# Rescheduling of the per-layer-embedding projection columns across the three phase tails, with the matching weight plan, prefetch settings and PE warm-up

A Trainium2 kernel in Tile, reviewed for correctness before it was run.

## The reference

~~~python
import math
import jax, jax.numpy as jnp
from jax import lax
import numpy as np
D_MODEL = 2048
BATCH = 1
SEQ = 256
DEPTH = 1
DEC_BATCH = 8
DEC_SEQ = 1
PAST_LEN = 2048
PAGE_SIZE = 128
D_MIX = 2 * D_MODEL
D_CONV_GRP = D_MIX // 4
D_SSM = D_MIX - D_CONV_GRP
HEAD_DIM = 64
N_SSM_HEADS = D_SSM // HEAD_DIM
N_SSM_GROUPS = 8
HEADS_PER_GROUP = N_SSM_HEADS // N_SSM_GROUPS
D_STATE = 128
SSM_CONV_W = 4
CONV_MOD_W = 31
CHUNK = 128
D_XBC = D_SSM + 2 * N_SSM_GROUPS * D_STATE
D_IN_PROJ = 2 * D_CONV_GRP + D_SSM + D_XBC + N_SSM_HEADS
D_FF = 5632
PLE_DIM = 256
EPS = 1e-6
kernel_name = "hymba_conformer_ssd_macaron_step"
def rmsnorm(x, g):
    xf = x.astype(jnp.float32)
    y = xf * lax.rsqrt(jnp.mean(xf * xf, axis=-1, keepdims=True) + EPS)
    return (y * g.astype(jnp.float32)).astype(x.dtype)
def layernorm(x, g, b):
    xf = x.astype(jnp.float32)
    mu = jnp.mean(xf, axis=-1, keepdims=True)
    xc = xf - mu
    y = xc * lax.rsqrt(jnp.mean(xc * xc, axis=-1, keepdims=True) + EPS)
    return (y * g.astype(jnp.float32) + b.astype(jnp.float32)).astype(x.dtype)
def swiglu(x, wg, wu, wd):
    return (jax.nn.silu(x @ wg) * (x @ wu)) @ wd
def causal_dwconv(x, buf, w, b):
    k = w.shape[0]
    xp = jnp.concatenate([buf.astype(x.dtype), x], axis=1)
    out = lax.conv_general_dilated(
        xp, w.astype(x.dtype)[:, None, :], window_strides=(1,), padding='VALID',
        dimension_numbers=('NWC', 'WIO', 'NWC'), feature_group_count=x.shape[-1])
    new_buf = xp[:, xp.shape[1] - (k - 1):]
    return out + b.astype(x.dtype), new_buf
def ssd(x, dt, a, bm, cm, d_skip, h0):
    b_, l = x.shape[0], x.shape[1]
    q = min(CHUNK, l)
    pad = (-l) % q
    if pad:
        padw = lambda t: jnp.pad(t, [(0, 0), (0, pad)] + [(0, 0)] * (t.ndim - 2))
        x, dt, bm, cm = padw(x), padw(dt), padw(bm), padw(cm)
    c = (l + pad) // q
    xc = x.reshape(b_, c, q, N_SSM_GROUPS, HEADS_PER_GROUP, HEAD_DIM)
    dtc = dt.reshape(b_, c, q, N_SSM_GROUPS, HEADS_PER_GROUP)
    bc = bm.reshape(b_, c, q, N_SSM_GROUPS, D_STATE)
    cc = cm.reshape(b_, c, q, N_SSM_GROUPS, D_STATE)
    a_cs = jnp.cumsum(dtc * a, axis=2)
    xdt = xc * dtc[..., None]
    idx = jnp.arange(q)
    mask = (idx[:, None] >= idx[None, :])[None, None, :, :, None, None]
    seg = a_cs[:, :, :, None] - a_cs[:, :, None, :]
    decay_ls = jnp.where(mask, jnp.exp(jnp.where(mask, seg, 0.0)), 0.0)
    cb = jnp.einsum('bclgn,bcsgn->bclsg', cc, bc)
    y_diag = jnp.einsum('bclsg,bclsgr,bcsgrp->bclgrp', cb, decay_ls, xdt)
    decay_to_end = jnp.exp(a_cs[:, :, -1:] - a_cs)
    chunk_states = jnp.einsum('bcsgn,bcsgr,bcsgrp->bcgrpn', bc, decay_to_end, xdt)
    chunk_decay = jnp.exp(a_cs[:, :, -1])
    def step(h, inp):
        dec, s = inp
        return h * dec[..., None, None] + s, h
    h_final, h_prev = lax.scan(step, h0, (jnp.moveaxis(chunk_decay, 1, 0),
                                          jnp.moveaxis(chunk_states, 1, 0)))
    h_prev = jnp.moveaxis(h_prev, 0, 1)
    y_off = jnp.einsum('bclgn,bcgrpn,bclgr->bclgrp', cc, h_prev, jnp.exp(a_cs))
    y = y_diag + y_off + d_skip[..., None] * xc
    y = y.reshape(b_, c * q, N_SSM_GROUPS, HEADS_PER_GROUP, HEAD_DIM)[:, :l]
    return y, h_final
def token_mixer(u, conv_buf, xbc_buf, h0, w_in, conv_mod_w, conv_mod_b, conv_mod_ln_g,
                conv_mod_ln_b, ssm_conv_w, ssm_conv_b, dt_bias, a_log, d_skip, ssm_norm_g, w_out):
    f32 = jnp.float32
    b_, l, _ = u.shape
    proj = u @ w_in
    s1 = D_CONV_GRP
    s2 = 2 * D_CONV_GRP
    s3 = s2 + D_SSM
    s4 = s3 + D_XBC
    glu_a, glu_b, z, xbc, dt_raw = jnp.split(proj, [s1, s2, s3, s4], axis=-1)
    v = glu_a * jax.nn.sigmoid(glu_b)
    v, new_conv_buf = causal_dwconv(v, conv_buf, conv_mod_w, conv_mod_b)
    v = jax.nn.silu(layernorm(v, conv_mod_ln_g, conv_mod_ln_b))
    xbc, new_xbc_buf = causal_dwconv(xbc, xbc_buf, ssm_conv_w, ssm_conv_b)
    xbc = jax.nn.silu(xbc)
    xs, bm, cm = jnp.split(xbc, [D_SSM, D_SSM + N_SSM_GROUPS * D_STATE], axis=-1)
    xs = xs.astype(f32).reshape(b_, l, N_SSM_GROUPS, HEADS_PER_GROUP, HEAD_DIM)
    bm = bm.astype(f32).reshape(b_, l, N_SSM_GROUPS, D_STATE)
    cm = cm.astype(f32).reshape(b_, l, N_SSM_GROUPS, D_STATE)
    dt = jax.nn.softplus(dt_raw.astype(f32) + dt_bias.astype(f32)).reshape(
        b_, l, N_SSM_GROUPS, HEADS_PER_GROUP)
    a = -jnp.exp(a_log.astype(f32)).reshape(N_SSM_GROUPS, HEADS_PER_GROUP)
    h0r = h0.astype(f32).reshape(b_, N_SSM_GROUPS, HEADS_PER_GROUP, HEAD_DIM, D_STATE)
    y, h_new = ssd(xs, dt, a, bm, cm,
                   d_skip.astype(f32).reshape(N_SSM_GROUPS, HEADS_PER_GROUP), h0r)
    yg = y.reshape(b_, l, D_SSM) * jax.nn.silu(z.astype(f32))
    yg = yg.reshape(b_, l, N_SSM_GROUPS, D_SSM // N_SSM_GROUPS)
    yg = yg * lax.rsqrt(jnp.mean(yg * yg, axis=-1, keepdims=True) + EPS)
    yg = (yg.reshape(b_, l, D_SSM) * ssm_norm_g.astype(f32)).astype(u.dtype)
    out = jnp.concatenate([v, yg], axis=-1) @ w_out
    h_new = h_new.reshape(b_, N_SSM_HEADS, HEAD_DIM, D_STATE)
    return out, new_conv_buf, new_xbc_buf, h_new
def decoder_layer(h, p, conv_buf, xbc_buf, h0,
                  norm_ffn1_pre, w_ffn1_gate, w_ffn1_up, w_ffn1_down, norm_ffn1_post,
                  norm_mix_pre, w_in, conv_mod_w, conv_mod_b, conv_mod_ln_g, conv_mod_ln_b,
                  ssm_conv_w, ssm_conv_b, dt_bias, a_log, d_skip, ssm_norm_g, w_out, norm_mix_post,
                  norm_ffn2_pre, w_ffn2_gate, w_ffn2_up, w_ffn2_down, norm_ffn2_post,
                  norm_ple_pre, w_ple_gate, w_ple_proj, norm_ple_post):
    h = h + 0.5 * rmsnorm(swiglu(rmsnorm(h, norm_ffn1_pre), w_ffn1_gate, w_ffn1_up, w_ffn1_down),
                          norm_ffn1_post)
    mix, cb, xb, hs = token_mixer(rmsnorm(h, norm_mix_pre), conv_buf, xbc_buf, h0, w_in,
                                  conv_mod_w, conv_mod_b, conv_mod_ln_g, conv_mod_ln_b,
                                  ssm_conv_w, ssm_conv_b, dt_bias, a_log, d_skip, ssm_norm_g, w_out)
    h = h + rmsnorm(mix, norm_mix_post)
    h = h + 0.5 * rmsnorm(swiglu(rmsnorm(h, norm_ffn2_pre), w_ffn2_gate, w_ffn2_up, w_ffn2_down),
                          norm_ffn2_post)
    gate = jax.nn.sigmoid(rmsnorm(h, norm_ple_pre) @ w_ple_gate)
    h = h + rmsnorm(gate * (p.astype(h.dtype) @ w_ple_proj), norm_ple_post)
    return h, cb, xb, hs
def setup_inputs(seed: int = 0) -> dict:
    key = jax.random.key(seed)
    ks = iter(jax.random.split(key, 48))
    f32 = jnp.float32
    def nrm(shape, scale):
        return scale * jax.random.normal(next(ks), shape, f32)
    def gain(shape):
        return 1.0 + 0.05 * jax.random.normal(next(ks), shape, f32)
    d = {}
    d['x_prompt'] = nrm((BATCH, SEQ, D_MODEL), 1.0)
    d['x_sample'] = nrm((DEC_BATCH, DEC_SEQ, D_MODEL), 1.0)
    d['state_conv_mod'] = nrm((DEPTH, DEC_BATCH, CONV_MOD_W - 1, D_CONV_GRP), 0.5)
    d['state_ssm_conv'] = nrm((DEPTH, DEC_BATCH, SSM_CONV_W - 1, D_XBC), 1.0)
    d['state_ssm'] = nrm((DEPTH, DEC_BATCH, N_SSM_HEADS, HEAD_DIM, D_STATE), 0.1)
    d['p_prompt'] = nrm((DEPTH, BATCH, SEQ, PLE_DIM), 1.0)
    d['p_sample'] = nrm((DEPTH, DEC_BATCH, DEC_SEQ, PLE_DIM), 1.0)
    d['norm_ffn1_pre'] = gain((DEPTH, D_MODEL))
    d['w_ffn1_gate'] = nrm((DEPTH, D_MODEL, D_FF), D_MODEL ** -0.5)
    d['w_ffn1_up'] = nrm((DEPTH, D_MODEL, D_FF), D_MODEL ** -0.5)
    d['w_ffn1_down'] = nrm((DEPTH, D_FF, D_MODEL), D_FF ** -0.5)
    d['norm_ffn1_post'] = gain((DEPTH, D_MODEL))
    d['norm_mix_pre'] = gain((DEPTH, D_MODEL))
    d['w_in'] = nrm((DEPTH, D_MODEL, D_IN_PROJ), D_MODEL ** -0.5)
    d['conv_mod_w'] = nrm((DEPTH, CONV_MOD_W, D_CONV_GRP), CONV_MOD_W ** -0.5)
    d['conv_mod_b'] = nrm((DEPTH, D_CONV_GRP), 0.02)
    d['conv_mod_ln_g'] = gain((DEPTH, D_CONV_GRP))
    d['conv_mod_ln_b'] = nrm((DEPTH, D_CONV_GRP), 0.02)
    d['ssm_conv_w'] = nrm((DEPTH, SSM_CONV_W, D_XBC), SSM_CONV_W ** -0.5)
    d['ssm_conv_b'] = nrm((DEPTH, D_XBC), 0.02)
    dt0 = jnp.exp(jax.random.uniform(next(ks), (DEPTH, N_SSM_HEADS), f32,
                                     minval=math.log(1e-3), maxval=math.log(1e-1)))
    d['dt_bias'] = dt0 + jnp.log(-jnp.expm1(-dt0))
    d['a_log'] = jnp.log(jax.random.uniform(next(ks), (DEPTH, N_SSM_HEADS), f32,
                                            minval=1.0, maxval=16.0))
    d['d_skip'] = gain((DEPTH, N_SSM_HEADS))
    d['ssm_norm_g'] = gain((DEPTH, D_SSM))
    d['w_out'] = nrm((DEPTH, D_MIX, D_MODEL), D_MIX ** -0.5)
    d['norm_mix_post'] = gain((DEPTH, D_MODEL))
    d['norm_ffn2_pre'] = gain((DEPTH, D_MODEL))
    d['w_ffn2_gate'] = nrm((DEPTH, D_MODEL, D_FF), D_MODEL ** -0.5)
    d['w_ffn2_up'] = nrm((DEPTH, D_MODEL, D_FF), D_MODEL ** -0.5)
    d['w_ffn2_down'] = nrm((DEPTH, D_FF, D_MODEL), D_FF ** -0.5)
    d['norm_ffn2_post'] = gain((DEPTH, D_MODEL))
    d['norm_ple_pre'] = gain((DEPTH, D_MODEL))
    d['w_ple_gate'] = nrm((DEPTH, D_MODEL, D_MODEL), D_MODEL ** -0.5)
    d['w_ple_proj'] = nrm((DEPTH, PLE_DIM, D_MODEL), PLE_DIM ** -0.5)
    d['norm_ple_post'] = gain((DEPTH, D_MODEL))
    return d
def reference(x_prompt, x_sample, state_conv_mod, state_ssm_conv, state_ssm, p_prompt, p_sample,
              norm_ffn1_pre, w_ffn1_gate, w_ffn1_up, w_ffn1_down, norm_ffn1_post,
              norm_mix_pre, w_in, conv_mod_w, conv_mod_b, conv_mod_ln_g, conv_mod_ln_b,
              ssm_conv_w, ssm_conv_b, dt_bias, a_log, d_skip, ssm_norm_g, w_out, norm_mix_post,
              norm_ffn2_pre, w_ffn2_gate, w_ffn2_up, w_ffn2_down, norm_ffn2_post,
              norm_ple_pre, w_ple_gate, w_ple_proj, norm_ple_post):
    hp, hs = x_prompt, x_sample
    bp = x_prompt.shape[0]
    cp_l, xp_l, sp_l, cs_l, xs_l, ss_l = [], [], [], [], [], []
    for i in range(DEPTH):
        lw = (norm_ffn1_pre[i], w_ffn1_gate[i], w_ffn1_up[i], w_ffn1_down[i], norm_ffn1_post[i],
              norm_mix_pre[i], w_in[i], conv_mod_w[i], conv_mod_b[i], conv_mod_ln_g[i],
              conv_mod_ln_b[i], ssm_conv_w[i], ssm_conv_b[i], dt_bias[i], a_log[i], d_skip[i],
              ssm_norm_g[i], w_out[i], norm_mix_post[i],
              norm_ffn2_pre[i], w_ffn2_gate[i], w_ffn2_up[i], w_ffn2_down[i], norm_ffn2_post[i],
              norm_ple_pre[i], w_ple_gate[i], w_ple_proj[i], norm_ple_post[i])
        zc = jnp.zeros((bp, CONV_MOD_W - 1, D_CONV_GRP), hp.dtype)
        zx = jnp.zeros((bp, SSM_CONV_W - 1, D_XBC), hp.dtype)
        zs = jnp.zeros((bp, N_SSM_HEADS, HEAD_DIM, D_STATE), jnp.float32)
        hp, cp, xp, sp = decoder_layer(hp, p_prompt[i], zc, zx, zs, *lw)
        hs, cs, xs, ss = decoder_layer(hs, p_sample[i], state_conv_mod[i], state_ssm_conv[i],
                                       state_ssm[i], *lw)
        cp_l.append(cp); xp_l.append(xp); sp_l.append(sp.astype(hp.dtype))
        cs_l.append(cs); xs_l.append(xs); ss_l.append(ss.astype(hs.dtype))
    new_conv_mod_prompt = jnp.stack(cp_l, axis=0)
    new_ssm_conv_prompt = jnp.stack(xp_l, axis=0)
    new_ssm_prompt = jnp.stack(sp_l, axis=0)
    new_conv_mod_sample = jnp.stack(cs_l, axis=0)
    new_ssm_conv_sample = jnp.stack(xs_l, axis=0)
    new_ssm_sample = jnp.stack(ss_l, axis=0)
    return (hp, hs, new_conv_mod_prompt, new_ssm_conv_prompt, new_ssm_prompt,
            new_conv_mod_sample, new_ssm_conv_sample, new_ssm_sample)
_drawn_inputs = setup_inputs
def setup_inputs(seed=0):
    import zlib
    import numpy as np
    out = dict(_drawn_inputs(seed))
    spreads = {}
    factors = {'conv_mod_b': 6.516,
     'conv_mod_ln_g': 4.764,
     'conv_mod_ln_b': 8.0,
     'd_skip': 16.439,
     'norm_ffn2_pre': 2.932,
     'norm_ffn2_post': 4.021,
     'norm_ple_pre': 17.518,
     'ssm_norm_g': 2.925,
     'norm_ple_post': 3.084}
    for name, (base, spread) in spreads.items():
        noise = np.random.default_rng([zlib.crc32(name.encode()), seed]).standard_normal(out[name].shape)
        drawn = base * np.exp(spread * noise) if base else spread * noise
        out[name] = __import__('jax').numpy.asarray(drawn.astype(out[name].dtype))
    for name, factor in factors.items():
        out[name] = (out[name] * factor).astype(out[name].dtype)
    return out
~~~

## The kernel before

This version passed the check below.

Parts that the change does not touch are left out, as marked.

~~~python
from collections import deque
from contextlib import ExitStack, nullcontext
import concourse.bass as bass
import concourse.tile as tile
from concourse import mybir
from concourse._compat import with_exitstack
from concourse.masks import make_identity
F32 = mybir.dt.float32
F32R = mybir.dt.float32r
AF = mybir.ActivationFunctionType
ALU = mybir.AluOpType
AX = mybir.AxisListType
LN_EXP = "natural_log_exp_and_others"
TABLES = {
    AF.Silu: "silu_and_others", AF.Sigmoid: "sigmoid_and_others", AF.Exp: LN_EXP, AF.Ln: LN_EXP,
}
P = 128
NP_ = 256
NS = 8
T = NP_ + NS
XSTRIDE = 576
DM = 2048
KD = DM // P
FF = 5632
KF = FF // P
CM = 8
GRP = 8
HPG = 6
GAINS = (("mix_post", "ffn2_pre"), ("ffn2_post", "ple_pre"))
NH = 48
KW = 31
EPS = 1e-6
MT_A, MT_B, MT_Z, MT_X, MT_BM, MT_CM, MT_DT = 0, 8, 16, 40, 64, 72, 80
FF_CHUNKS = [(0, 16), (16, 32), (32, 44)]
FIRST_FF, FIRST_IN, FIRST_PG = 7, 8, 7
PP = (8, 12)
GLU_IN = (0, 2, 4, 6)
def _in_order():
    out = [("dt", MT_DT)]
    glu = 0
    def pair():
        nonlocal glu
        out.append(("gb", MT_B + glu))
        out.append(("ga", MT_A + glu))
        glu += 1
    for g in range(GRP):
        z = [("z", MT_Z + 3 * g + j) for j in range(3)]
        if g == 0:
            out.extend(z)
            out.append(("C", MT_CM))
        out.append(("B", MT_BM + g))
        out.append(("x", MT_X + 3 * g))
        if g and g in GLU_IN:
            pair()
        out.append(("x", MT_X + 3 * g + 1))
        if not g:
            pair()
        out.append(("x", MT_X + 3 * g + 2))
        if g + 1 < GRP:
            out.append(("C", MT_CM + g + 1))
        if g:
            out.extend(z)
    while glu < CM:
        pair()
    return out
IN_ORDER = _in_order()
def _plan():
    plan = []
    k16 = list(range(KD))
    def embed(lo, hi):
        plan.append(("pp", [0, 1], list(range(lo, hi))))
    def ffn(i):
        gu = f"gu{i}"
        for q in range(8):
            plan.append((gu, k16[2 * q : 2 * q + 2], list(range(FIRST_FF))))
        for lo, hi in FF_CHUNKS:
            for m in range(max(2 * lo, FIRST_FF), 2 * hi):
                plan.append((gu, k16, [m]))
            for m in range(KD):
                plan.append((f"dn{i}", list(range(lo, hi)), [m]))
    ffn(1)
    embed(0, PP[0])
    first = [m for _, m in IN_ORDER[:FIRST_IN]]
    for q in range(8):
        plan.append(("in", k16[2 * q : 2 * q + 2], first))
    for _, m in IN_ORDER[FIRST_IN:]:
        plan.append(("in", k16, [m]))
    for q in range(6):
        plan.append(("out", list(range(CM + 4 * q, CM + 4 * q + 4)), [0, 1, 2, 3]))
    for m in range(4, KD, 2):
        for q in range(3):
            plan.append(("out", list(range(CM + 8 * q, CM + 8 * q + 8)), [m, m + 1]))
    for m in range(0, KD, 2):
        plan.append(("out", list(range(CM)), [m, m + 1]))
    embed(PP[0], PP[1])
    ffn(2)
    embed(PP[1], KD)
    for q in range(8):
        plan.append(("pg", k16[2 * q : 2 * q + 2], list(range(FIRST_PG))))
    for m in range(FIRST_PG, KD):
        plan.append(("pg", k16, [m]))
    return plan
PLAN = _plan()
_COLS = {}
# ... lines 105 to 113 left out
NV = _off
class Weights:
    AHEAD = 2
# ... lines 117 to 123 left out
    def load(self, between=(), then=(), keep=lambda ins: ins, defer=None):
# ... lines 125 to 129 left out
        with nullcontext() if between else tc.high_priority(offset=1000):
            for a in range(0, n, 8):
                behind = between[a // 8]() if a // 8 < len(between) else None
                m = min(8, n - a)
                own = PLAN[i][0] == "pp" and self.own
                raw, hi, lo = (
                    (own or self.pool).tile(
# ... lines 137 to 140 left out
                for c in range(0, m, step):
                    d = min(m, c + step)
                    self.dma = nc.sync.dma_start(raw[:, c:d], src[:, a + c : a + d, :])
                    def high(hi=hi[:, c:d], raw=raw[:, c:d]):
                        self.hi = nc.scalar.copy(hi, raw).ins
                    if a and defer == "second":
                        self.later.append(high)
                    else:
                        with nullcontext() if behind is None else tc.issue_after(behind):
                            high()
                    def low(lo=lo[:, c:d], raw=raw[:, c:d], hi=hi[:, c:d]):
                        self.lo = keep(
                            nc.vector.tensor_tensor(out=lo, in0=raw, in1=hi.bitcast(F32), op=ALU.subtract)
                        ).ins
                    if defer:
                        self.later.append(low)
                        continue
                    with nullcontext() if self.hold is None else tc.issue_after(self.hold):
                        low()
                if a // 8 < len(then):
                    then[a // 8]()
                tiles += [(hi[:, k, :], lo[:, k, :]) for k in range(m)]
        self.done.append(tiles)
    def flush(self, behind=None):
        with self.tc.issue_after(behind) if behind else nullcontext(), self.tc.high_priority(offset=1000):
            self.later.popleft()()
    def next(self, fill=True, defer=None, more=False):
        want = min(self.at + 1 + self.AHEAD, len(PLAN))
        while fill and len(self.done) < want:
            self.load(defer=defer)
        if more:
            self.load(defer="second")
        tiles, self.done[self.at] = self.done[self.at], None
        self.at += 1
        return tiles
@with_exitstack
def kernel_body(ctx: ExitStack, tc: tile.TileContext, a: dict):
    nc = tc.nc
    PS = bass.MemoryType.PSUM
    cpool = ctx.enter_context(tc.tile_pool(name="cpool", bufs=1))
    xpool = ctx.enter_context(tc.tile_pool(name="xpool", bufs=32))
    wpool = ctx.enter_context(tc.tile_pool(name="wpool", bufs=4))
    apool = ctx.enter_context(tc.tile_pool(name="apool", bufs=1))
    actx = ctx.enter_context(ExitStack())
    ps = ctx.enter_context(tc.tile_pool(name="ps", bufs=3, space=PS))
    acc_ps = actx.enter_context(tc.tile_pool(name="acc_ps", bufs=5, space=PS))
    dram = ctx.enter_context(tc.tile_pool(name="dram", bufs=1, space=bass.MemoryType.DRAM))
# ... lines 188 to 191 left out
    def acc_tile():
        return acc_ps.tile([P, T], F32, tag="acc", bufs=5, name=nm("acc"))
    def ps_tile(shape):
        return ps.tile(shape, F32, tag="ps", bufs=3, name=nm("ps"))
    def tmp():
        return apool.tile([P, T], F32, tag="tmp", bufs=6, name=nm("tmp"))
    def act_tile():
        t = xpool.tile([P, XSTRIDE], F32R, tag="act", bufs=32, name=nm("act"))
        return t[:, : 2 * T].rearrange("p (i t) -> p i t", i=2)
    def ytile():
        return apool.tile([P, T], F32, tag="y", bufs=16, name=nm("y"))
    def h_tile():
        return apool.tile([P, 4, T], F32, tag="h", bufs=4, name=nm("h"))
    def rtile():
        return apool.tile([P, T], F32, tag="rr", bufs=3, name=nm("rr"))
# ... lines 207 to 209 left out
    def tt(out, in0, in1, op, eng=None):
        return (eng or nc.vector).tensor_tensor(out=out, in0=in0, in1=in1, op=op)
    def stt(out, in0, scalar, in1, op0, op1):
        return nc.vector.scalar_tensor_tensor(
# ... lines 214 to 216 left out
    def after(ins):
        if order["last"] is not None:
            tc.add_manual_dep(
# ... lines 220 to 228 left out
    def act(out, in_, func, bias=0.0, scale=1.0):
# ... lines 230 to 234 left out
        return i
    traced = [None]
    def mm3(acc, wt, x, first, last, keep=lambda ins: ins):
        hi, lo = wt
        keep(nc.tensor.matmul(acc, hi, x[:, 0, :], start=first, stop=False))
        keep(nc.tensor.matmul(acc, hi, x[:, 1, :], start=False, stop=False))
        traced[0] = keep(nc.tensor.matmul(acc, lo, x[:, 0, :], start=False, stop=last)).ins
        return traced[0]
    def split(x, gain=None, keep=lambda ins: ins):
        t = act_tile()
        if gain is None:
            nc.scalar.copy(t[:, 0, :], x)
            tt(t[:, 1, :], x, t[:, 0, :].bitcast(F32), ALU.subtract)
# ... lines 248 to 251 left out
    class SumSq:
        def __init__(self, n, tag="run", pool=None, direct=1, fast=False, eng=None, urgent=False):
            self.n, self.i, self.tag, self.pool = n, 0, tag, pool or apool
            self.eng, self.urgent = eng or nc.gpsimd, urgent
            self.direct, self.fast, self.parts = direct, fast, []
        def add(self, x, gain=1.0):
            if self.i == 0:
                self.run = self.pool.tile([P, T], F32, tag=self.tag, bufs=1, name=nm("run"))
# ... lines 260 to 270 left out
        def add_plain(self, s):
            if self.i == 0:
                self.run = self.pool.tile([P, T], F32, tag=self.tag, bufs=1, name=nm("run"))
# ... lines 274 to 279 left out
            self.i += 1
        def total(self, behind=None, keep=lambda ins: ins, between=None):
            p = ps_tile([P, T])
            with tc.issue_after(behind) if behind is not None else nullcontext():
                for i, s in enumerate(self.parts):
                    last = i == len(self.parts) - 1
# ... lines 286 to 296 left out
    vec = cpool.tile([P, NV], F32, name="vec")
    ident = cpool.tile([P, P], F32, name="ident")
    make_identity(nc, ident)
    ones = cpool.tile([P, P], F32, name="ones")
    nc.gpsimd.memset(ones, 1.0)
    eps1 = cpool.tile([P, 1], F32, name="eps1")
# ... lines 303 to 307 left out
    bg = deque()
    def warm(n, p=None):
        p = ps_tile([P, P]) if p is None else p
        for _ in range(n):
            tc.keep_in_program_order(nc.tensor.matmul(p, ones, ident, start=True, stop=True))
        return p
    def gemm_first(xs, kts, nunits, nm=4, late=None, aside=(5, 6)):
        accs = [ps_tile([P, T]) if m in aside else acc_tile() for m in range(nm)]
        n = 0
        per = len(kts) // nunits
        for _ in range(nunits):
            w = ws.next()
            for kk in range(per):
                end = late and n == len(kts) - 1
                for m in range(nm):
                    if end and m == 3:
                        late()
                    keep = tc.keep_in_program_order if end and m else lambda ins: ins
                    mm3(accs[m], w[nm * kk + m], xs[kts[n]], n == 0, n == len(kts) - 1, keep)
                n += 1
        return accs
    def gemm_one(xs, kts, acc=None, **how):
        acc = acc_tile() if acc is None else acc
        for n, wt in enumerate(ws.next(**how)):
            mm3(acc, wt, xs[kts[n]], n == 0, n == len(kts) - 1)
        assert n == len(kts) - 1
        return acc
    def ffn(xs, sq, done, ysq, how):
        r, eq = rtile(), rtile()
        spare = []
        def scale():
            p = sq.total(keep=tc.keep_in_program_order)
            spare.append(p)
            rsqrt(r, p, eps1, 1.0 / DM)
            with tc.high_priority():
                nc.vector.tensor_scalar(
                    out=eq, in0=p, scalar1=EPS / P, scalar2=EPS * EPS * DM / P, op0=ALU.mult, op1=ALU.add
                )
        mids = {}
# ... lines 347 to 351 left out
        def mid(f, g, pu):
            p = tmp()
            tt(p, g, pu, ALU.mult)
            mids[f] = split(p)
        accs = gemm_first(xs, k16, 8, FIRST_FF, scale)
        def column(m):
            return accs[m] if m < FIRST_FF else gemm_one(xs, k16, acc=spare.pop() if spare else None)
        ys = [None] * KD
        for c, (lo, hi) in enumerate(FF_CHUNKS):
            for f in range(lo, hi):
                g = gate(column(2 * f))
                mid(f, g, column(2 * f + 1))
# ... lines 364 to 366 left out
            for m in range(KD):
                acc = gemm_one(mids, list(range(lo, hi)), **(how.get(m, {}) if end else {}))
                if bg and m % 8 == 4:
                    bg.popleft()()
                if c == 0:
                    ys[m] = ytile()
                    nc.scalar.copy(ys[m], acc)
                else:
                    with tc.high_priority() if m == KD - 1 else nullcontext():
                        i = tt(ys[m], ys[m], acc, ALU.add)
                if end:
                    if ws.later:
                        ws.flush(i.ins)
                    done(m, ys[m])
                    while ws.later:
                        ws.flush(ysq.squared)
                    if m == 2:
                        ysq.add_plain(eq)
            for f in range(lo, hi):
                del mids[f]
        return ys, eq
    def embed(lo, hi, out, **how):
        w = ws.next(**how)
        for m in range(lo, hi):
            acc = acc_tile()
            for i in range(2):
                mm3(acc, w[i * (hi - lo) + m - lo], pacts[i], i == 0, i == 1, tc.keep_in_program_order)
            out(m, acc)
            yield m
    def ysq_total(ysq, cols):
        return ysq.total(traced[0], tc.keep_in_program_order, lambda: next(cols))
    def ffn_scale(ysq, cols):
        rs = rtile()
        with tc.high_priority():
            rsqrt(rs, ysq_total(ysq, cols), scale=4.0 / DM)
        return rs
    def residual(k, y, rs, gain, keep=lambda ins: ins):
        t = tmp()
        keep(stt(t, y, V(gain, k), rs, ALU.mult, ALU.mult))
        keep(tt(H(k), H(k), t, ALU.add))
    k16 = list(range(KD))
    xs = []
    def load_x(k, n):
        if not k:
            nc.sync.dma_start(vec[:, :KD], a["vec"][:, :KD])
        nc.sync.dma_start(h4[k // 4][:, k % 4 : k % 4 + n, :], a["x"][:, k : k + n, :])
        xs.extend(split(H(i), V("ffn1_pre", i)) for i in range(k, k + n))
    ws.load([lambda: load_x(0, 1), lambda: load_x(1, 1)])
    rounded = [ws.hi]
    for q in range(1, 8):
        ws.load([lambda k=2 * q: load_x(k, 2)])
        rounded.append(ws.hi)
    nc.sync.dma_start(vec[:, KD:], a["vec"][:, KD:])
    both = cpool.tile([P, 2], F32, name="both")
    for i, (post, pre) in enumerate(GAINS):
        tt(both[:, i : i + 1], V(post), V(pre), ALU.mult, nc.gpsimd)
    sq = SumSq(KD, eng=nc.vector, direct=0)
    for k in range(KD):
        with tc.issue_after(rounded[min(k // 2 + 1, 7)]):
            sq.add(H(k))
    shist = cpool.tile([P, 40, NS], F32, name="shist")
    vhist = cpool.tile([P, CM, NS], F32, name="vhist")
    ectx = ctx.enter_context(ExitStack())
    ep = ectx.enter_context(tc.tile_pool(name="early", bufs=1))
    def hist_ssm():
        sst = ep.tile([P, 3, 40, NS], F32, name="sst")
        with tc.issue_after(ws.dma.ins):
            nc.sync.dma_start(a["xold"], a["sst"][:, 1:])
            nc.sync.dma_start(sst, a["sst"])
        o = _COLS["scw"][0]
        scw = vec[:, o : o + 160].rearrange("p (c k) -> p c k", k=4)
# ... lines 438 to 441 left out
    def hist_mod():
        cst = ep.tile([P, KW - 1, CM, NS], F32, name="cst")
        with tc.issue_after(ws.dma.ins):
            nc.sync.dma_start(a["cold"], a["cst"][:, 1:])
            nc.sync.dma_start(cst, a["cst"])
        o = _COLS["cmw"][0]
        cmw = vec[:, o : o + CM * KW].rearrange("p (c k) -> p c k", k=KW)
# ... lines 449 to 454 left out
    bg.append(hist_mod)
    ysq, hy, yy = (
        SumSq(n, f"run{i}", ep, urgent=not i, direct=d) for i, n, d in ((0, KD + 1, 1), (1, KD, 0), (2, KD, 1))
    )
    def done1(m, y):
        gain = V("ffn1_post", m)
        ysq.add(y)
        if m == 1:
            table(LN_EXP)
        t = ep.tile([P, T], F32, tag="hy", bufs=3, name=nm("hy"))
        stt(t, y, gain, H(m), ALU.mult, ALU.mult)
        hy.add_plain(t)
        yy.add(y, gain)
        act(y, y, AF.Identity, scale=gain)
    pacts = []
    def load_p():
        pt = act_tile().bitcast(F32)
        nc.sync.dma_start(pt, a["p"])
        pacts[:] = [split(pt[:, k, :]) for k in range(2)]
    def store_column(pool):
        t = [None]
        def out(m, acc):
            if m % 2 == 0:
                t[0] = pool.tile([P, 2, T], F32, tag="pp", bufs=3, name=nm("pp"))
            nc.scalar.copy(t[0][:, m % 2, :], acc)
            if m % 2:
                nc.sync.dma_start(pproj[:, m - 1 : m + 1, :], t[0])
        return out
    pproj = dram.tile([P, PP[1], T], F32, name="pproj")
    warm(12)
    ys, eq = ffn(xs, sq, done1, ysq, {KD - 2: dict(defer="low"), KD - 1: dict(fill=False)})
    load_p()
    cols = embed(0, PP[0], store_column(ep), fill=False)
    rs = ffn_scale(ysq, cols)
    keep_order = tc.keep_in_program_order
    q2, r = tmp(), rtile()
    with tc.high_priority():
        pyy, phy = yy.total(keep=keep_order), hy.total(keep=keep_order)
        keep_order(tt(q2, pyy, rs, ALU.mult))
        keep_order(stt(q2, phy, 2.0, q2, ALU.mult, ALU.add))
        keep_order(tt(q2, q2, rs, ALU.mult))
        keep_order(stt(q2, eq, P / EPS, q2, ALU.mult, ALU.add))
        act(r, q2, AF.Ln, scale=1.0 / DM)
        rdone = act(r, r, AF.Exp, scale=-0.5).ins
    us = []
    def update_h(k):
        t = tmp()
        keep_order(tt(t, ys[k], rs, ALU.mult))
        keep_order(tt(H(k), H(k), t, ALU.add))
    def make_u(k):
        if k:
            update_h(k)
        u, x = tmp(), act_tile()
        keep_order(stt(u, H(k), V("mix_pre", k), r, ALU.mult, ALU.mult))
# ... lines 509 to 515 left out
    def load_with_u(q):
        ws.load(
            [lambda i=i: make_u(2 * q + i) for i in range(2)],
            [lambda i=i: make_low(2 * q + i) for i in range(2)], keep_order,
        )
    rounded = [rdone]
    update_h(0)
    load_with_u(0)
    for _ in cols:
        pass
    for q in range(1, 8):
        load_with_u(q)
    ectx.close()
    hsave = dram.tile([P, KD, T], F32, name="hsave")
    for q in range(4):
        nc.sync.dma_start(hsave[:, 4 * q : 4 * q + 4, :], h4[q])
    mctx = ctx.enter_context(ExitStack())
    mp = mctx.enter_context(tc.tile_pool(name="mp", bufs=1))
    tri = mp.tile([P, P], F32, name="tri")
    nc.gpsimd.memset(tri, 1.0)
    nc.gpsimd.affine_select(
        out=tri, in_=tri, pattern=[[1, P]], compare_op=ALU.is_ge, fill=0.0, base=0, channel_multiplier=-1
    )
    tm = mp.tile([P, 2, 2, NH], F32, name="tm")
    acs = mp.tile([P, 2, NH], F32, name="acs")
    dte = mp.tile([P, 2, NH], F32, name="dte")
    cd = mp.tile([P, NH], F32, name="cd")
    dtp = mp.tile([P, 24, NS], F32, name="dtp")
    eap = cpool.tile([P, 24, NS], F32, name="eap")
    xds = cpool.tile([P, 24, NS], F32, name="xds")
    xos = {}
    d_dt = dram.tile([2, NH, NS], F32, name="d_dt")
    d_cs = dram.tile([NH, NP_], F32, name="d_cs")
    d_bc = dram.tile([GRP, 2, NS, P], F32, name="d_bc")
    def do_dt(acc):
# ... lines 551 to 564 left out
        na = mp.tile([P, 1], F32, name="na")
# ... lines 566 to 569 left out
        )
        nc.sync.dma_start(d_dt[0], dt[:, NP_:])
        ed = mp.tile([P, NS], F32, name="ed")
        act(ed[:NH], dta[:, NP_:], AF.Exp)
        nc.sync.dma_start(d_dt[1], ed[:NH])
        return dt, dta, i.ins
    def do_sums(dta):
        cs = tmp()[:NH]
        for c in range(2):
            cols = slice(P * c, P * c + P)
            nc.vector.tensor_tensor_scan(cs[:, cols], ones[:NH], dta[:, cols], 0.0, ALU.mult, ALU.add)
        nc.scalar.dma_start(d_cs, cs[:, :NP_])
        return cs
# ... lines 583 to 597 left out
    def load_dt():
        with tc.issue_after(ws.dma.ins):
            for i, dst in ((0, dtp), (1, eap)):
                for q in range(2):
                    nc.sync.dma_start(
                        dst[64 * q : 64 * q + 64],
                        d_dt[i].rearrange("(j q) b -> q j b", q=2)[q].partition_broadcast(64),
# ... lines 605 to 610 left out
    def do_conv(acc, i, out):
        q, e = xo_piece(i)
        if q not in xos:
            xos[q] = [mp.tile([P, 10, 3 + NS], F32, tag="xo", bufs=2, name=nm("xo")), 0]
        nc.scalar.copy(xos[q][0][:, e, :], acc[:, NP_ - 3 :])
        xos[q][1] += 1
        if xos[q][1] == 10:
            t = xos[q][0]
            for (lo, n), src in xo_runs(q):
                nc.sync.dma_start(a["xo"][:, lo : lo + n, :], t[:, src : src + n, :])
        act(out, acc, AF.Identity, bias=V("scb", i), scale=V("scw", 4 * i + 3))
        for d in range(1, 4):
# ... lines 623 to 634 left out
    def do_glu(i, pb, pa):
        if i < len(GLU_IN) + 2:
            v = apool.tile([P, T], F32, tag="v", bufs=2, name=nm("v"))
        else:
            v = yp.tile([P, T], F32, tag="v2", bufs=4, name=nm("v"))
# ... lines 640 to 642 left out
        tt(v, v, pa, ALU.mult)
        nc.sync.dma_start(a["vo"][i], v[:, NP_ - 30 :])
        o = ytile()
        vout.append(o)
        act(o, v, AF.Identity, bias=V("cmb", i), scale=V("cmw", i * KW + KW - 1))
        tt(o[:, NP_:], o[:, NP_:], vhist[:, i, :], ALU.add)
        for d in range(1, KW):
            bg.append(
                lambda d=d: stt(
                    o[:, d:NP_], v[:, : NP_ - d], V("cmw", i * KW + KW - 1 - d), o[:, d:NP_], ALU.mult, ALU.add
                )
# ... lines 654 to 669 left out
    def load_sums(g):
# ... lines 671 to 676 left out
        ab = [mp.tile([P, HPG, P], F32, tag="ab", bufs=2, name=nm("ab")) for _ in range(2)]
        for c, t in enumerate(ab):
            load(t, d_cs[hs, P * c : P * c + P].partition_broadcast(P))
        ea = mp.tile([P, 3, P], F32, tag="ea", bufs=1, name=nm("ea"))
# ... lines 681 to 696 left out
    def to_memory(g, i, t):
        pr = ps_tile([P, P])
        nc.tensor.transpose(pr[:NS], t[:, NP_:], ident)
        rows = mp.tile([P, P], F32, tag="rows", bufs=1, name=nm("rows"))
# ... lines 701 to 703 left out
    def load_cbc(g):
        cbcs[g] = mp.tile([P, NS, P], F32, tag="cbc", bufs=1, name=nm("cbc"))
        with tc.issue_after(ws.dma.ins):
            nc.sync.dma_start(cbcs[g], d_bc[g, 1].partition_broadcast(P))
    def load_state(g, j):
        h0s[g, j] = mp.tile([P, NS, P], F32, tag="h0", bufs=2, name=nm("h0"))
        with tc.issue_after(ws.dma.ins):
            nc.sync.dma_start(h0s[g, j], a["hst"][3 * g + j])
    def state_times_c(g, j):
        if not j:
            ychs[g] = mp.tile([P, 3, NS], F32, tag="ych", bufs=1, name=nm("ych"))
# ... lines 715 to 727 left out
    def ssd(g, bf, cf, xt, ab, ea):
# ... lines 729 to 731 left out
        for c in range(2):
# ... lines 733 to 737 left out
            t = mp.tile([P, HPG, 64], F32, tag="xdt", bufs=2, name=nm("xdt"))
# ... lines 739 to 747 left out
        for c in range(2):
            t = mp.tile([P, HPG, 64], F32, tag="xde", bufs=1, name=nm("xde"))
# ... lines 750 to 752 left out
            s = mp.tile([P, HPG, 64], F32, tag="st", bufs=2, name=nm("st"))
# ... lines 754 to 776 left out
    def ssd_samples(g, bf, cf, xt, y):
# ... lines 778 to 780 left out
        prod = mp.tile([P, NS], F32, tag="prod", bufs=1, name=nm("prod"))
# ... lines 782 to 786 left out
        sy = mp.tile([P, 3, NS], F32, tag="sy", bufs=1, name=nm("sy"))
# ... lines 788 to 792 left out
    def gate_begin(g, y, zs):
# ... lines 794 to 797 left out
        return g, y, sq
    def gate_end(g, y, sq):
        t = tmp()
        rsqrt(t, sq.total(traced[0]), eps1, 1.0 / 384)
# ... lines 802 to 809 left out
    for n, (kind, m) in enumerate(IN_ORDER):
# ... lines 811 to 815 left out
        elif kind == "B":
            g = m - MT_BM
            bcs[g, 0] = mp.tile([P, T], F32, tag="b", bufs=2, name=nm("b"))
# ... lines 819 to 833 left out
        elif kind == "C":
            g = m - MT_CM
            bcs[g, 1] = mp.tile([P, T], F32, tag="c", bufs=2, name=nm("c"))
# ... lines 837 to 886 left out
        elif kind == "ga":
            do_glu(nglu, pb, acc)
            nglu += 1
            if nglu == len(GLU_IN) + 1:
# ... lines 891 to 893 left out
                yp = yctx.enter_context(tc.tile_pool(name="yp", bufs=1))
# ... lines 895 to 899 left out
    for k in range(CM + 16, CM + 24):
        outk[k] = split(outk[k])
    ys = [None] * KD
    def out1(m, acc):
        ys[m] = ytile() if m < 8 else yp.tile([P, T], F32, tag="y2", bufs=8, name=nm("y2"))
        nc.scalar.copy(ys[m], acc)
        for _ in range(10):
            if bg:
                bg.popleft()()
    def gemm_pair(kts, **how):
        accs = [acc_tile() for _ in range(2)]
        for u in range(0, len(kts), 8):
            w = ws.next(**how)
            for m in range(2):
                for i in range(8):
                    mm3(accs[m], w[2 * i + m], outk[kts[u + i]], u + i == 0, u + i == len(kts) - 1)
        return accs
    accs = gemm_first(outk, list(range(CM, CM + 24)), 6, 4)
    for m in range(4):
        out1(m, accs[m])
    for m in range(4, KD, 2):
        accs = gemm_pair(list(range(CM, CM + 24)))
        out1(m, accs[0])
        out1(m + 1, accs[1])
    while bg:
        bg.popleft()()
    ysq = SumSq(KD, urgent=True)
    for m in range(0, KD, 2):
        accs = gemm_pair(list(range(CM)), more=m == KD - 2)
        if m < 8:
            h4[m // 2] = h_tile()
            with tc.issue_after(ws.dma.ins):
                nc.sync.dma_start(h4[m // 2], hsave[:, 2 * m : 2 * m + 4, :])
        for i in range(2):
            with tc.high_priority() if m + i == KD - 1 else nullcontext():
                added = tt(ys[m + i], ys[m + i], accs[i], ALU.add)
            ysq.add(ys[m + i])
        if m == 0:
            table(LN_EXP)
# ... lines 939 to 942 left out
    while ws.later:
        ws.flush(ysq.squared)
    def update_input(rs, stage):
        post, pre = GAINS[stage]
        xs, sq = [], SumSq(KD, eng=nc.vector, direct=0)
        with tc.high_priority():
            t, x, u = tmp(), act_tile(), tmp()
            keep_order(stt(t, ys[0], both[:, stage : stage + 1], rs, ALU.mult, ALU.mult))
            keep_order(stt(x[:, 0, :], H(0), V(pre), t, ALU.mult, ALU.add))
            keep_order(stt(u, H(0), V(pre), t, ALU.mult, ALU.add))
            keep_order(tt(x[:, 1, :], u, x[:, 0, :].bitcast(F32), ALU.subtract))
            xs.append(x)
            for k in range(1, 5):
                residual(k % 4, ys[k % 4], rs, post, keep_order)
                if k > 1:
                    xs.append(split(H(k - 1), V(pre, k - 1), keep_order))
        for k in range(4, KD + 2):
            if k < KD:
                residual(k, ys[k], rs, post)
                xs.append(split(H(k), V(pre, k)))
            for i in (k - 2, k - 3, k - 4) if k == 4 else (k - 2,):
                sq.add(H(i))
        return xs, sq
    cols = embed(PP[0], PP[1], store_column(yp), fill=False)
    with tc.high_priority():
        rs = rms_scale(ysq_total(ysq, cols), DM)
    for _ in cols:
        pass
    xs, sq = update_input(rs, 0)
    yctx.close()
    ws.own = ctx.enter_context(tc.tile_pool(name="pw", bufs=1))
    uctx = ctx.enter_context(ExitStack())
    up = uctx.enter_context(tc.tile_pool(name="up", bufs=2))
    def update(j, bb):
        s = up.tile([P, NS, P], F32, tag="s", bufs=3, name=nm("s"))
        with tc.issue_after(ws.dma.ins):
            nc.sync.dma_start(s, a["hst"][j])
        tt(s, s, eap[:, j, :].unsqueeze(2).to_broadcast([P, NS, P]), ALU.mult, nc.gpsimd)
        for b in range(NS):
            stt(s[:, b, :], bb[:, b, :], xds[:, j, b : b + 1], s[:, b, :], ALU.mult, ALU.add)
        nc.sync.dma_start(a["nss"][j], s)
    bbs = {}
    def update_all(j):
        if j % 3 == 0:
            bbs[0] = up.tile([P, NS, P], F32, tag="bb", bufs=2, name=nm("bb"))
            with tc.issue_after(ws.dma.ins):
                nc.sync.dma_start(bbs[0], d_bc[j // 3, 0].partition_broadcast(P))
        update(j, bbs[0])
    for j in range(24):
        bg.append(lambda j=j: update_all(j))
    ysq = SumSq(KD + 1, urgent=True)
    def done2(m, y):
        ysq.add(y)
        if m == 1:
            table(LN_EXP)
        if m == 8:
            load_p()
    ys, eq = ffn(xs, sq, done2, ysq, {KD - 1: dict(more=True)})
    assert not bg
    uctx.close()
    gp = ctx.enter_context(tc.tile_pool(name="gp", bufs=1))
    e4 = [gp.tile([P, 4, T], F32, tag="e4", bufs=4, name=nm("e4")) for _ in range(4)]
    cols = embed(PP[1], KD, lambda m, acc: nc.scalar.copy(e4[m // 4][:, m % 4, :], acc), fill=False)
    rs = ffn_scale(ysq, cols)
    for _ in cols:
        pass
    xs, sq = update_input(rs, 1)
    r = rtile()
    esq = SumSq(KD, fast=True)
    spare = []
    def scale():
        spare.append(sq.total(keep=keep_order))
        rsqrt(r, spare[0], eps1, 1.0 / DM)
    accs = gemm_first(xs, k16, 8, FIRST_PG, scale)
    for m in range(KD):
        if m % 4 == 0 and m < PP[1]:
            with tc.issue_after(ws.dma.ins):
                nc.sync.dma_start(e4[m // 4], pproj[:, m : m + 4, :])
        e = e4[m // 4][:, m % 4, :]
        acc = accs[m] if m < FIRST_PG else gemm_one(xs, k16, acc=spare.pop() if spare else None)
        t = tmp()
        tt(t, acc, r, ALU.mult)
        act(t, t, AF.Sigmoid)
        tt(e, e, t, ALU.mult)
        esq.add(e)
        if m < KD - 1:
            act(e, e, AF.Identity, scale=V("ple_post", m))
    actx.close()
    tps = ctx.enter_context(tc.tile_pool(name="tps", bufs=1, space=PS))
    sums = []
    def begin_sum():
        if len(sums) < len(TAIL_TENSOR):
            p = tps.tile([P, T], F32, tag="sum", bufs=3, name=nm("sum"))
            k = TAIL_TENSOR[len(sums)]
            tc.keep_in_program_order(nc.tensor.matmul(p, ident, H(k), start=True, stop=False))
            sums.append(p)
    def begin_sums():
        for _ in range(2):
            begin_sum()
    total = esq.total(keep=keep_order, between=begin_sums)
    begin_sums()
    rp = ps_tile([P, T])
    rs = rtile()
    act(rs, total, AF.Ln, bias=eps1, scale=1.0 / DM)
    act(rp, rs, AF.Exp, scale=-0.5)
    last = act(rs, rs, AF.Exp, scale=-0.5).ins
    e = e4[-1][:, 3, :]
    with tc.issue_after(last):
        act(e, e, AF.Identity, scale=V("ple_post", KD - 1))
# ... lines 1052 to 1055 left out
    def store(k, n):
        nc.sync.dma_start(a["y"][:, k : k + n, :], pair(h4, k, n))
    for k, n in TAIL_GENERAL:
        e, h = pair(e4, k, n), pair(h4, k, n)
        tc.keep_in_program_order(tt(e, e, rows(rs, n), ALU.mult, nc.gpsimd))
        tc.keep_in_program_order(tt(h, h, e, ALU.add, nc.gpsimd))
        store(k, n)
    for k, n in TAIL_VECTOR:
        e, h = pair(e4, k, n), pair(h4, k, n)
        on_pe = [i for i in range(k, k + n) if i in TAIL_TENSOR]
        if on_pe:
            tc.keep_in_program_order(tt(e, e, rows(rp, n), ALU.mult))
            for i in on_pe:
                p = sums[TAIL_TENSOR.index(i)]
                nc.tensor.matmul(p, ident, pair(e4, i, 1)[:, 0, :], start=False, stop=True)
                nc.scalar.copy(H(i), p)
                begin_sum()
            store(k, n)
            continue
        t = tps.tile([P, 2, 512], F32, tag="prod", bufs=1, name=nm("prod"))[:, :n, :T]
        tc.keep_in_program_order(tt(t, e, rows(rp, n), ALU.mult))
        tc.keep_in_program_order(tt(h, h, t, ALU.add))
        store(k, n)
TAIL_VECTOR = [(0, 2), (2, 1), (3, 1), (4, 2), (6, 2), (8, 2), (10, 1), (11, 1)]
TAIL_TENSOR = [0, 1, 2, 4, 5, 6, 7]
TAIL_GENERAL = [(12, 2), (14, 2)]
_OUTS = [
# ... lines 1083 to 1095 left out
def layout(inp):
    import numpy as np
    f32 = np.float32
    g = {k: np.asarray(v)[0] for k, v in inp.items() if k not in ("x_prompt", "x_sample")}
    mats = {}
    for i in (1, 2):
# ... lines 1102 to 1107 left out
    mats["out"] = _tiles(g["w_out"])
    mats["pp"] = _tiles(g["w_ple_proj"])
    mats["pg"] = _tiles(g["w_ple_gate"])
    w = np.zeros((len(PLAN), P, 16 * P), f32)
    for i, (name, kts, mts) in enumerate(PLAN):
        u = mats[name][kts][:, :, mts].transpose(1, 0, 2, 3)
        w[i, :, : u.shape[1] * u.shape[2] * P] = u.reshape(P, -1)
    xs = np.concatenate([np.asarray(inp["x_prompt"])[0], np.asarray(inp["x_sample"])[:, 0]], axis=0)
    ps = np.concatenate([g["p_prompt"][0], g["p_sample"][:, 0]], axis=0)
    vec = np.zeros((P, NV), f32)
# ... lines 1118 to 1133 left out
    arrays = {
        "w": w,
        "x": _feat(xs.T),
        "p": _feat(ps.T),
        "vec": vec,
# ... lines 1139 to 1143 left out
def build(arrays):
    import concourse.bacc as bacc
    nc = bacc.Bacc("TRN2", target_bir_lowering=False, num_devices=1)
    aps = {}
    for name, v in arrays.items():
        aps[name] = nc.dram_tensor(f"in_{name}", v.shape, mybir.dt.from_np(v.dtype), kind="ExternalInput").ap()
    for name, shape in _OUTS:
        aps[name] = nc.dram_tensor(f"out_{name}", shape, F32, kind="ExternalOutput").ap()
# ... lines 1152 to 1154 left out
def collect(o):
    import numpy as np
    y = o["y"].transpose(2, 1, 0).reshape(T, DM)
    vo = o["vo"].transpose(2, 0, 1).reshape(KW - 1 + NS, CM * P)
# ... lines 1159 to 1174 left out
def kernel(**inputs):
    from concourse.bass_utils import run_bass_kernel_spmd
    arrays = layout(inputs)
    nc = build(arrays)
# ... lines 1179 to 1181 left out
~~~

## The change

The projection `p @ w_ple_proj` is computed in spare TensorE time while norm statistics are pending, and its columns are parked in the DRAM tile `pproj`. The change moves this work earlier: twelve columns after the first FFN, as two weight units of eight and four, the last four after the mixer, and none after the second FFN. Where no columns remain, dummy matmuls keep the PE clock warm. The final loop then reads all sixteen columns back from `pproj`.

~~~diff
--- before.py
+++ after.py
@@ -1,5 +1,6 @@
 from collections import deque
+from itertools import chain
 from contextlib import ExitStack, nullcontext
 import concourse.bass as bass
 import concourse.tile as tile
 from concourse import mybir
@@ -32,9 +33,9 @@
 EPS = 1e-6
 MT_A, MT_B, MT_Z, MT_X, MT_BM, MT_CM, MT_DT = 0, 8, 16, 40, 64, 72, 80
 FF_CHUNKS = [(0, 16), (16, 32), (32, 44)]
 FIRST_FF, FIRST_IN, FIRST_PG = 7, 8, 7
-PP = (8, 12)
+PP = (12, 16)
 GLU_IN = (0, 2, 4, 6)
 def _in_order():
     out = [("dt", MT_DT)]
     glu = 0
@@ -67,9 +68,10 @@
 def _plan():
     plan = []
     k16 = list(range(KD))
     def embed(lo, hi):
-        plan.append(("pp", [0, 1], list(range(lo, hi))))
+        if lo < hi:
+            plan.append(("pp", [0, 1], list(range(lo, hi))))
     def ffn(i):
         gu = f"gu{i}"
         for q in range(8):
             plan.append((gu, k16[2 * q : 2 * q + 2], list(range(FIRST_FF))))
@@ -78,9 +80,10 @@
                 plan.append((gu, k16, [m]))
             for m in range(KD):
                 plan.append((f"dn{i}", list(range(lo, hi)), [m]))
     ffn(1)
-    embed(0, PP[0])
+    embed(0, 8)
+    embed(8, PP[0])
     first = [m for _, m in IN_ORDER[:FIRST_IN]]
     for q in range(8):
         plan.append(("in", k16[2 * q : 2 * q + 2], first))
     for _, m in IN_ORDER[FIRST_IN:]:
@@ -385,17 +388,19 @@
             for f in range(lo, hi):
                 del mids[f]
         return ys, eq
     def embed(lo, hi, out, **how):
+        if lo == hi:
+            return
         w = ws.next(**how)
         for m in range(lo, hi):
             acc = acc_tile()
             for i in range(2):
                 mm3(acc, w[i * (hi - lo) + m - lo], pacts[i], i == 0, i == 1, tc.keep_in_program_order)
             out(m, acc)
             yield m
     def ysq_total(ysq, cols):
-        return ysq.total(traced[0], tc.keep_in_program_order, lambda: next(cols))
+        return ysq.total(traced[0], tc.keep_in_program_order, lambda: next(cols, None) is not None or warm(4))
     def ffn_scale(ysq, cols):
         rs = rtile()
         with tc.high_priority():
             rsqrt(rs, ysq_total(ysq, cols), scale=4.0 / DM)
@@ -481,11 +486,12 @@
                 nc.sync.dma_start(pproj[:, m - 1 : m + 1, :], t[0])
         return out
     pproj = dram.tile([P, PP[1], T], F32, name="pproj")
     warm(12)
-    ys, eq = ffn(xs, sq, done1, ysq, {KD - 2: dict(defer="low"), KD - 1: dict(fill=False)})
+    ys, eq = ffn(xs, sq, done1, ysq, {KD - 2: dict(defer="low"), KD - 1: dict(fill=PP[0] > 8, defer="low")})
     load_p()
-    cols = embed(0, PP[0], store_column(ep), fill=False)
+    out = store_column(ep)
+    cols = chain(embed(0, 8, out, fill=False), embed(8, PP[0], out, fill=False))
     rs = ffn_scale(ysq, cols)
     keep_order = tc.keep_in_program_order
     q2, r = tmp(), rtile()
     with tc.high_priority():
@@ -967,8 +973,10 @@
     with tc.high_priority():
         rs = rms_scale(ysq_total(ysq, cols), DM)
     for _ in cols:
         pass
+    if PP[0] == PP[1]:
+        warm(11)
     xs, sq = update_input(rs, 0)
     yctx.close()
     ws.own = ctx.enter_context(tc.tile_pool(name="pw", bufs=1))
     uctx = ctx.enter_context(ExitStack())
@@ -1005,8 +1013,10 @@
     cols = embed(PP[1], KD, lambda m, acc: nc.scalar.copy(e4[m // 4][:, m % 4, :], acc), fill=False)
     rs = ffn_scale(ysq, cols)
     for _ in cols:
         pass
+    if PP[1] == KD:
+        warm(11)
     xs, sq = update_input(rs, 1)
     r = rtile()
     esq = SumSq(KD, fast=True)
     spare = []
@@ -1015,10 +1025,11 @@
         rsqrt(r, spare[0], eps1, 1.0 / DM)
     accs = gemm_first(xs, k16, 8, FIRST_PG, scale)
     for m in range(KD):
         if m % 4 == 0 and m < PP[1]:
+            n = min(4, PP[1] - m)
             with tc.issue_after(ws.dma.ins):
-                nc.sync.dma_start(e4[m // 4], pproj[:, m : m + 4, :])
+                nc.sync.dma_start(e4[m // 4][:, :n, :], pproj[:, m : m + n, :])
         e = e4[m // 4][:, m % 4, :]
         acc = accs[m] if m < FIRST_PG else gemm_one(xs, k16, acc=spare.pop() if spare else None)
         t = tmp()
         tt(t, acc, r, ALU.mult)
~~~

## The check

The check is the build for the chip, then a run in the instruction-level simulator with its race detector on. The run must end, and the outputs must be finite and agree with the reference within bounds. The ways it can end:

A. it passes
B. a data race: two accesses to the same memory (SBUF, PSUM or DRAM) that nothing orders, a PSUM bank conflict among them
C. a semaphore race: a wait that different increments can meet, or an increment or clear that is not ordered with a wait and can change what the wait sees
D. deadlock or hang: instructions wait on each other for ever, whether the build finds the cycle, the simulator stops, or the run times out
E. NaN or inf turns up in an output or on the way
F. wrong values: finite, but they differ from the reference by more than the check allows
G. a read of memory that was never written or still holds another tile's data, or an access out of bounds
H. the build refuses the kernel: no space, an operand or instruction that the hardware rules do not allow, or a check of the builder such as low-precision accumulation
I. the chip stops the program with an error

## The review, before the run

**Plan against consumption.** `PP = (12, 16)` gives pp units for columns 0–7 (16 tiles), 8–11 (8 tiles) and 12–15 (8 tiles). All fit the 16-tile row of `w`. `embed(16, 16)` adds no plan entry, and the generator returns before `ws.next`, so `at` stays aligned.

Call the last two down units of FFN 1 D14 and D15.
- At D14, `want = at + 3` loads the first pp unit.
- At D15, `fill=PP[0] > 8` is true and loads exactly one more, the second pp unit.
- Both embeds use `fill=False`, so the eight `load_with_u` calls still load the eight first `in` units.
- `chain` calls the second `ws.next` only when the first generator is exhausted. `done[at]` is then the second pp unit, although `in` unit 0 is already loaded behind it.

**Deferred low halves.** With `defer="low"` at D15, the closures enter `ws.later`. The same iteration empties it through `ws.flush(i.ins)` and `while ws.later: ws.flush(ysq.squared)`. No low half is left for a matmul to read unwritten. FFN 2 already flushed at m = 15, so `ysq.squared` exists there.

**Weight slots, FFN 1 to mixer (least trusted place).** The tile call is not shown; suppose four chunk slots per tag. The chunk order is D14 (2), D15 (2), pp 0–7 (2), pp 8–11 (1), then `in`.
- `in` 0's second chunk now waits for a chunk of the first pp unit, hence for column 7.
- `in` 1's second chunk waits for the second pp unit, hence for columns 8–11.
- The `in` low halves sit in a kept Vector order. What they wait for is PE work traced before `load_with_u(1)`, plus Scalar copies and stores.
- None of that work depends on `in` weights or on `make_u`.
- From `in` 2 on, each chunk waits for the unit two before it, as earlier. No cycle appears.

**Weight slots, FFN 2 to gate.** `more=True` at D15 now reaches gate unit 2, because no pp unit lies between.
- With four slots, its hi and lo tiles wait for gate unit 0's matmuls, which need `update_input`.
- Its high and low instructions are not kept in program order; `issue_after` only pushes them later.
- Nothing in `update_input` waits for them. Its raw slot needs only the low halves of earlier units.
- This costs time but does not deadlock.

**Own pool.** `pw` is still opened, but no pp unit is loaded after that point, so it holds no tile. SBUF need falls. An empty pool is a small builder risk.

**Empty iterator.** `next(cols, None) is not None or warm(4)` handles column 0 correctly, since 0 is not None. `begin_sums`, which is also passed as `between`, returns None, so the return value appears unused.

**PSUM.** `warm(4)` inside `total` takes a different `ps` tile, hence a different bank, while `p` accumulates. Only PE writes the warm tiles, with `start=True, stop=True`, as the existing `warm(12)` does. There are three `ps` slots: `p` and two others. The FFN's aside and spare tiles are finished by then. `warm(11)` runs once, after FFN 2, because `PP[0] != PP[1]`.

**`pproj` and `e4`.** `pproj` grows to 16 columns. Column pairs (0,1) to (10,11) are stored through one shared `out`, and (12,13) and (14,15) through `store_column(yp)`. The boundary at 8 is even, so no pair is split.

The final loop loads at m = 0, 4, 8 and 12 with n = 4 each, so `e4[3]` is fully written before use. It no longer receives the Scalar copies. Four tiles on `bufs=4` make the new first-write order harmless. `pproj` is a Tile DRAM tile, so its stores and loads are ordered.

**Dead work.** `load_p()` at m = 8 of FFN 2 still fills `pacts`, and nothing reads them. Act tiles in use there are 12 + 3 = 15 of 32, and the three are released after their last use.

**Numerics.** The same three-term products are computed, and an fp32 trip through DRAM changes nothing. Weight indexing `i * (hi - lo) + m - lo` matches both unit widths.

Chances: A 0.88, B 0.01, C 0.01, D 0.05, E 0.01, F 0.01, G 0.01, H 0.02, I 0.00.

Forecast: A.

## The result

The version deadlocked.

~~~text
DeadlockException: Deadlock detected!
Tile whi392_0_27424 (needed by I-27427, InstTensorCopy from kernel.py::148) is waiting for a slot of tag 'whi' of pool 'wpool' (bufs=4); all of that tag's slots are held by whi390_0_27359, whi390_8_27365, whi391_0_27412, whi391_8_27418.
Tile wraw394_0_27756 (needed by I-27759, InstDMACopy from kernel.py::146) is waiting for a slot of tag 'wraw' of pool 'wpool' (bufs=4); all of that tag's slots are held by wraw392_0_27423, wraw392_8_27428, wraw393_0_27702, wraw393_8_27708.
If the tiles on a line above must be live at the same time, raise bufs= for their tag or give some of them another tag.
  line 1189, in kernel: nc = build(arrays)
  line 1163, in build: with tile.TileContext(nc, schedule_with_timeline_sim=True) as tc:
~~~

## Why

**Which units these are.** Each `ffn` adds 8 + 25 + 16 + 32 + 16 + 24 + 16 = 137 plan entries. In the new plan FFN 1 is 0–136 and the pp units are 137 and 138. The `in` units are 139–219, the `out` units 220–251, the last pp unit 252 and FFN 2 is 253–389. `embed(PP[1], KD)` adds nothing, so 390 is gate unit 0, 391 unit 1 and 392 unit 2. The naming line is left out, but the numbers fit this reading. From 393 to 394 the raw tiles are 54 apart, which is 12 numbers for a load plus 42 matmuls (2 k × 7 columns × 3) of one gate unit.

**The lines at fault.** FFN 2 still ends with `{KD - 1: dict(more=True)}`. At its last down unit `at` is 389, so `want` is 392. The fill loop loads 391, and `if more:` then loads 392 with `defer="second"`. The tile spacing confirms this. The two `whi391` tiles are 6 numbers apart. The two `wraw392` tiles are only 5 apart, because the low half was deferred.

Before the change a pp unit stood at 389 and FFN 2 ended at 388. The same call then loaded 390 and 391, and 392 was loaded by the first `ws.next()` of the gate's `gemm_first`, after `update_input(rs, 1)`. That pp unit, loaded after `ws.own` is set, took its tiles from `pw`. Dropping it moved the load of 392 ahead of `update_input`.

**The slots.** A gate unit has 14 tiles, so two chunks. Units 390 and 391 take all four `whi` slots.

In code order the waiter comes first. I-27427, the copy into `whi392_0`, is traced in FFN 2's last down column, and its low halves are flushed there. `update_input(rs, 1)` follows, and only then come the gate matmuls that read and free `whi390`. They need `xs[0]` and `xs[1]` from `update_input`.

**Closing the cycle.** Slots alone give one direction: the copy waits for later matmuls. The cycle needs something between the two that waits for the copy.

The likely link is the Vector engine. `ws.flush` traces the low halves of 392 there, and each reads its `hi`. After them stand kept instructions such as `keep_order(stt(t, ys[0], both[:, stage : stage + 1], rs, ALU.mult, ALU.mult))`. If a kept instruction also stays behind earlier Vector work, the loop is: copy, low half, `update_input`, gate unit 0, slot, copy. This is inferred; the message does not print the link. An order on ScalarE through `act`, partly left out, is not excluded.

**The second line of the message** is a consequence. The `wraw392` tiles cannot be released before the low halves of 392. The `whi393` tiles must follow `whi392` in tag order, so the `wraw393` tiles stay held too.

**Repair (not run).** Use `{KD - 1: dict(defer="second")}` for FFN 2. The fill loop then loads only 391, deferred as before the change, and 392 returns to `gemm_first`, after `update_input`. This removes the early request rather than silencing the check. Raising `bufs=` for the weight tags of `wpool` to 6 would also give 392 its slots, but whether SBUF has room is not shown.

**Not involved, as far as shown.** The deadlock names only tiles 390 to 394, so the FFN 1 and mixer hand-overs did not stop the scheduler. No `ps` tile is listed, so nothing points at the `warm` calls, and nothing points at the `pproj` reads. Whether the repaired version passes the rest of the check is open.

## On a chip

The build stops with the exception, so no program reaches a chip. If instructions were issued under the same unsatisfiable order they would hang, which the Trainium skill's "Debugging Trainium Hangs" gives as a usual kernel-level cause; no chip run is shown.

## The review in hindsight

The review found the waiter and the holder: "`more=True` at D15 now reaches gate unit 2", and its tiles "wait for gate unit 0's matmuls, which need `update_input`". The step that most likely went wrong is "Nothing in `update_input` waits for them." It was argued from the fact that the high and low halves are not themselves kept in order. That does not show that the kept Vector instructions traced after them are free to pass them, and the review never established that property of `keep_order`.

A comparison with the old plan would have raised the risk before any run. There the same `more=True` stopped at gate unit 1, four chunks for the four slots the review had supposed. Gate unit 2 was requested only inside `gemm_first`, after `update_input`. The change put a fifth and a sixth chunk ahead of the producer of `xs`, an order the passing version did not have at this hand-over.

"least trusted place" was given to the FFN 1 hand-over, which the tool does not name, and D got only 0.05.

## What to carry to other kernels

When an entry is removed from a prefetch plan, recount how far each "one more" load now reaches, and compare its chunks with the slots of the tag. If the extra load must wait for matmuls traced later, list everything traced between the load and those matmuls. Treat any ordered instruction there, on an engine that the load also uses, as a possible link of a cycle until shown otherwise. Moving a load ahead of the producer of those matmuls' inputs can be a change of dependence, not only of timing.
